# A change to a kernel

A Trainium2 kernel in Tile for eight cores. Each change is traced through the code before it is run; then its result is given, and at the end why.

## The inputs

From the reference program:

~~~python
D_MODEL = 1024
BATCH = 1
SEQ = 512
DEPTH = 1
DEC_BATCH = 1
DEC_SEQ = 512
PAST_LEN = 128
N_HEADS = 8
QK_NOPE_DIM = 128
QK_ROPE_DIM = 64
QK_HEAD_DIM = QK_NOPE_DIM + QK_ROPE_DIM
V_HEAD_DIM = 128
Q_LORA_RANK = 384
KV_LORA_RANK = 256
ATTN_WIDTH = N_HEADS * V_HEAD_DIM
CONV_WIDTH = D_MODEL
CONV_KERNEL = 31
CONV_PAD = (CONV_KERNEL - 1) // 2
ROPE_THETA = 10000.0
Q_BLOCK = 128
EPS = 1e-6
SPLIT_SIZES = (Q_LORA_RANK, KV_LORA_RANK, QK_ROPE_DIM, ATTN_WIDTH, 2 * CONV_WIDTH, CONV_WIDTH, D_MODEL, D_MODEL)
D_IN = Q_LORA_RANK + KV_LORA_RANK + QK_ROPE_DIM + ATTN_WIDTH + 2 * CONV_WIDTH + CONV_WIDTH + D_MODEL + D_MODEL
kernel_name = "hybrid_mla_conformer_gated_encoder"
_drawn_inputs = setup_float32
def setup_float32(seed: int = 0) -> dict:
    key = jax.random.key(0)
    ks = jax.random.split(key, 20)
    f32 = jnp.float32
    def w(k, shape, fan_in):
        return jax.random.normal(k, shape, f32) * (fan_in ** -0.5)
    def gain(k, shape):
        return 1.0 + 0.02 * jax.random.normal(k, shape, f32)
    return {
        "x_prompt": jax.random.normal(ks[0], (BATCH, SEQ, D_MODEL), f32),
        "x_sample": jax.random.normal(ks[1], (DEC_BATCH, DEC_SEQ, D_MODEL), f32),
        "norm_g": gain(ks[2], (DEPTH, D_MODEL)),
        "w_in": w(ks[3], (DEPTH, D_MODEL, D_IN), D_MODEL),
        "q_lora_g": gain(ks[4], (DEPTH, Q_LORA_RANK)),
        "w_uq": w(ks[5], (DEPTH, Q_LORA_RANK, N_HEADS * QK_HEAD_DIM), Q_LORA_RANK),
        "kv_lora_g": gain(ks[6], (DEPTH, KV_LORA_RANK)),
        "w_ukv": w(ks[7], (DEPTH, KV_LORA_RANK, N_HEADS * (QK_NOPE_DIM + V_HEAD_DIM)), KV_LORA_RANK),
        "q_head_g": gain(ks[8], (DEPTH, QK_HEAD_DIM)),
        "k_head_g": gain(ks[9], (DEPTH, QK_HEAD_DIM)),
        "w_o_attn": w(ks[10], (DEPTH, ATTN_WIDTH, D_MODEL), ATTN_WIDTH),
        "dw_kernel": w(ks[11], (DEPTH, CONV_KERNEL, CONV_WIDTH), CONV_KERNEL),
        "dw_bias": 0.02 * jax.random.normal(ks[12], (DEPTH, CONV_WIDTH), f32),
        "conv_ln_g": gain(ks[13], (DEPTH, CONV_WIDTH)),
        "conv_ln_b": 0.02 * jax.random.normal(ks[14], (DEPTH, CONV_WIDTH), f32),
        "w_pw2": w(ks[15], (DEPTH, CONV_WIDTH, D_MODEL), CONV_WIDTH),
        "w_out": w(ks[16], (DEPTH, D_MODEL, D_MODEL), D_MODEL),
    }
def setup_float32(seed=0):
    import zlib
    import numpy as np
    out = dict(_drawn_inputs(seed))
    spreads = {}
    factors = {'norm_g': 8.0,
     'q_lora_g': 8.0,
     'kv_lora_g': 8.0,
     'q_head_g': 8.0,
     'k_head_g': 8.0,
     'dw_bias': 25.884,
     'conv_ln_g': 37.222,
     'conv_ln_b': 38.838}
    for name, (base, spread) in spreads.items():
        noise = np.random.default_rng([zlib.crc32(name.encode()), seed]).standard_normal(out[name].shape)
        drawn = base * np.exp(spread * noise) if base else spread * noise
        out[name] = __import__('jax').numpy.asarray(drawn.astype(out[name].dtype))
    for name, factor in factors.items():
        out[name] = (out[name] * factor).astype(out[name].dtype)
    return out
def setup_inputs():
    return {k: jnp.asarray(v).astype(jnp.bfloat16) for k, v in setup_float32(0).items()}
~~~

## The kernel

This version passes the check below.

~~~python
import contextlib
import math
import numpy as np
import ml_dtypes
import concourse.bass as bass
from concourse.libnrt import PhysicalAddress, get_dma_mask_from_physical, physical_to_logical_core_id
from concourse import mybir
BF = mybir.dt.bfloat16
F32 = mybir.dt.float32
F16 = mybir.dt.float16
I32 = mybir.dt.int32
AF = mybir.ActivationFunctionType
OP = mybir.AluOpType
AX = mybir.AxisListType
ABH = ("core_a", "core_b", "hbm")
GROUPS = [list(range(8))]
EPS = 1e-6
def input_shard_spec():
    return {
        "x_prompt": (None, ABH, None),
        "x_sample": (None, ABH, None),
        "w_uq": (None, None, ABH),
        "w_ukv": (None, None, ABH),
        "dw_kernel": (None, None, ABH),
        "dw_bias": (None, ABH),
    }
def _consts():
    b = ml_dtypes.bfloat16
    mask = np.zeros((128, 32), np.float32)
    for p in range(128):
        mask[p, p % 32] = 0.5
    sel = np.zeros((32, 4, 8), np.float32)
    for s in range(4):
        for i in range(8):
            sel[4 * i + s, s, i] = 1.0
    selp = np.zeros((128, 32), np.float32)
    selp[:32] = sel.reshape(32, 32)
    cb = np.concatenate([mask, selp], axis=1).astype(b)
    half = 32
    inv = 1.0 / (10000.0 ** (np.arange(half, dtype=np.float32) / np.float32(half)))
    ang = np.arange(512, dtype=np.float32)[None, :] * inv.astype(np.float32)[:, None]
    c, s = np.cos(ang).astype(np.float32), np.sin(ang).astype(np.float32)
    ct = np.concatenate([c, c, -s, s], axis=0).astype(np.float16)
    return cb, ct
def kernel(tc, ins, outs):
    nc = tc.nc
    cb_np, ct_np = _consts()
    cb_d = nc.inline_tensor(cb_np, name="cb_const")
    ct_d = nc.inline_tensor(ct_np, name="ct_const")
    w_in = ins["w_in"]
    E = mybir.EngineType
    with tc.sbuf_pool(name="sb", bufs=1) as sb, tc.psum_pool(name="ps", bufs=8) as psp, tc.sbuf_pool(name="tf", bufs=4) as tf, tc.sbuf_pool(name="ab", bufs=3) as ab:
        with contextlib.ExitStack() as order:
            order.enter_context(tc.manual_schedule(engines={E.PE, E.SP, E.DVE, E.Activation}))
            _body(tc, nc, ins, outs, w_in, cb_d, ct_d, sb, psp, tf, ab)
def _body(tc, nc, ins, outs, w_in, cb_d, ct_d, sb, psp, tf, ab):
    def T(name, shape, dt=BF, tag=None):
        return sb.tile(shape, dt, name=name, tag=tag or name)
    def F(name, shape):
        return tf.tile(shape, F32, name=name, tag="f")
    def PS(name):
        return psp.tile([128, 512], F32, name=name, tag="b")
    mm = nc.tensor.matmul
    sp, act, dve, pool = nc.sync, nc.scalar, nc.vector, nc.gpsimd
    wz = T("wz", [128, 512], tag="junk")
    dve.memset(wz[:], 0.0)
    wps = PS("wps")
    for _ in range(6):
        mm(wps[:], lhsT=wz[:, 0:128], rhs=wz[:], start=True, stop=True)
    xs = [T(f"xs{s}", [128, 512]) for s in range(2)]
    for s in range(2):
        sp.dma_start(out=xs[s][:], in_=ins[("x_prompt", "x_sample")[s]][0].rearrange("t (h d) -> (t h) d", h=2))
    pair = T("pair", [128, 64, 2])
    dve.memset(pair[:], 0.0)
    fold = T("fold", [128, 2, 64])
    dve.memset(fold[:], 0.0)
    identt = T("identt", [128, 128])
    dve.memset(identt[:], 0.0)
    for b in range(2):
        pool.affine_select(
            out=pair[:].rearrange("p a b -> p b a"), in_=pair[:].rearrange("p a b -> p b a"), compare_op=OP.not_equal, fill=1.0 / 1024,
            base=-b, pattern=[[0, 2], [-2, 64]], channel_multiplier=1)
    pool.affine_select(out=fold[:], in_=fold[:], compare_op=OP.not_equal, fill=1.0, base=0, pattern=[[-1, 2], [-2, 64]], channel_multiplier=1)
    pool.affine_select(out=identt[:], in_=identt[:], compare_op=OP.not_equal, fill=1.0, base=0, pattern=[[-1, 128]], channel_multiplier=1)
    ident = identt[:]
    gn = T("gn", [8, 128])
    cb = T("cb", [128, 64])
    mask = cb[:, 0:32]
    sel = cb[0:32, 32:64]
    wlat = [T(f"wlat{h}", [128, 4, 768], tag=f"R{h}") for h in range(2)]
    def rows(b, cols):
        return w_in[0, :, cols].rearrange("(j b p) e -> b p j e", j=2, b=4)[b]
    def load_lat(b, lo, hi, at):
        sp.dma_start(out=wlat[b // 2][:, 2 * (b % 2) : 2 * (b % 2) + 2, at : at + hi - lo], in_=rows(b, slice(lo, hi)))
    load_lat(0, 384, 704, 384)
    sp.dma_start(out=gn[:], in_=ins["norm_g"][0].rearrange("(c p) -> c p", p=128))
    for b in range(1, 4):
        load_lat(b, 384, 704, 384)
    for b in range(2):
        load_lat(b, 0, 384, 0)
    dwk = T("dwk", [32, 128])
    dve.memset(dwk[:], 0.0)
    gl = T("gl", [2, 128])
    glq = T("glq", [128, 3])
    gr = T("gr", [2, 128])
    gh = T("gh", [3, 128])
    gln = T("gln", [16, 128])
    pid = nc.sync.partition_id()
    def load_cols(t, col, n):
        sp.dma_start(out=t[:], in_=w_in[0, :, bass.ds(col, n)].rearrange("(c p) e -> p c e", p=128))
    wcab = T("wcab", [128, 8, 2, 128])
    def load_glu(b, gs=(1, 0)):
        for g in gs:
            sp.dma_start(out=wcab[:, 2 * b : 2 * b + 2, g, :], in_=rows(b, bass.ds(pid * 128 + 1728 + 1024 * g, 128)))
    load_glu(0, (1,))
    sp.dma_start(out=cb[:], in_=cb_d[:, :])
    eps1 = T("eps1", [128, 1], F32)
    dve.memset(eps1[:], EPS)
    warm = T("warm", [128, 1], F32)
    act.activation(warm[:], eps1[:], AF.Sqrt)
    ones = T("ones", [128, 128])
    dve.memset(ones[:], 1.0)
    halfm = T("halfm", [128, 128])
    dve.memset(halfm[:], 0.5)
    eps192 = T("eps192", [128, 1], F32)
    dve.memset(eps192[:], 192.0 * EPS)
    junk = T("junk2", [128, 2, 512], tag="sqkn")
    ssa = [T(f"ssa{s}", [128, 1]) for s in range(2)]
    ssd = [T(f"ssd{s}", [128, 1]) for s in range(2)]
    stdx = T("stdx", [128, 2], F32)
    rx = T("rx", [128, 2], F32)
    dx = [T(f"dx{s}", [128, 128]) for s in range(2)]
    gps = PS("gps")
    order = nc.allow_low_precision(reason="quarter-row sums of squares go to the PE")
    order.__enter__()
    for s in range(2):
        act.activation(junk[:, s, 0:256], xs[s][:, 0:256], AF.Square, accum_out=ssa[s][:])
        dve.scalar_tensor_tensor(out=junk[:, s, 256:512], in0=xs[s][:, 256:512], scalar=1.0, in1=xs[s][:, 256:512], op0=OP.mult, op1=OP.mult, accum_out=ssd[s][:])
    dve.tensor_copy(gl[:, 0:1], fold[0:2, 0, 0:1])
    dve.tensor_copy(glq[:, 0:1], fold[:, 0, 0:1])
    dve.tensor_copy(gr[:, 0:1], fold[0:2, 0, 0:1])
    pool.dma_start(out=glq[:], in_=ins["q_lora_g"][0].rearrange("(p c) -> p c", p=128))
    pool.dma_start(out=gl[:], in_=ins["kv_lora_g"][0].rearrange("(c p) -> c p", p=128))
    pool.dma_start(out=dwk[0:31, :], in_=ins["dw_kernel"][0])
    for i, g in enumerate(("q_head_g", "k_head_g")):
        pool.dma_start(out=gr[i : i + 1, 0:64], in_=ins[g][0][128:192].unsqueeze(0))
    order.__exit__(None, None, None)
    for s in range(2):
        for k, t in enumerate((ssa, ssd)):
            mm(gps[:, 8 + s : 9 + s], lhsT=pair[:].rearrange("p a b -> p (a b)"), rhs=t[s][:], start=k == 0, stop=k == 1)
    Gn = T("Gn", [128, 8], F32)
    mm(gps[:, 0:8], lhsT=gn[:], rhs=ident[0:8, 0:8], start=True, stop=True)
    for _ in range(2):
        mm(wps[:], lhsT=wz[:, 0:128], rhs=wz[:], start=True, stop=True)
    act.activation(stdx[:], gps[:, 8:10], AF.Sqrt, bias=eps1[:])
    dve.reciprocal(rx[:], stdx[:])
    for s in range(2):
        dve.tensor_scalar(dx[s][:], fold[:].rearrange("p h t -> p (h t)"), rx[:, s : s + 1], None, op0=OP.mult)
    dve.tensor_copy(Gn[:], gps[:, 0:8])
    for h in range(2):
        act.copy(wlat[h][:, :, 704:736], wlat[h][:, :, 672:704])
        act.copy(wlat[h][:, :, 736:768], wlat[h][:, :, 640:672])
    hown = [T(f"hown{b}", [128, 2, 128]) for b in range(4)]
    hall = [T(f"hall{b}", [128, 2, 8, 128]) for b in range(4)]
    tps = [PS(f"tp{b}") for b in range(4)]
    for s in range(2):
        for b in range(4):
            mm(tps[b][:, s * 128 : s * 128 + 128], lhsT=xs[s][:, b * 128 : b * 128 + 128], rhs=dx[s][:], start=True, stop=True)
    for b in range(4):
        n = 1 if b == 0 else 2
        for h in range(0, 2, n):
            dve.tensor_tensor(
                out=hown[b][:, h : h + n, :].rearrange("p h (s t) -> p h s t", s=2),
                in0=tps[b][:, 0:256].rearrange("p (s h t) -> p h s t", s=2, h=2)[:, h : h + n],
                in1=Gn[:].rearrange("p (h b) -> p b h", h=2)[:, b, h : h + n].unsqueeze(2).unsqueeze(3).to_broadcast([128, n, 2, 64]), op=OP.mult)
        if b == 0:
            dve.tensor_copy(wcab[0:1, 0, 0, 0:1], hown[0][0:1, 0, 0:1])
    load_glu(0, (0,))
    load_glu(1)
    upad = T("upad", [128, 2, 544])
    dve.memset(upad[:], 0.0)
    wga = T("wga", [128, 8, 128])
    wukv = T("wukv", [128, 2, 256])
    wuq3 = T("wuq3", [128, 3, 192])
    wuqr = T("wuqr", [128, 3, 128])
    ct = T("ct", [128, 512], F16)
    wgc = T("wgc", [128, 8, 128])
    wmg = [T(f"wmg{k}", [128, 8, 128]) for k in range(2)]
    lk, stL, lq = PS("lk"), PS("stL"), PS("lq")
    sqL = T("sqL", [128, 5, 128])
    stdL = T("stdL", [128, 2, 128], F32)
    rL = T("rL", [128, 2, 128], F32)
    lat = [T("latk", [128, 3, 128]), T("latq", [128, 3, 128])]
    la = [T("lak", [128, 8, 3, 128], tag="R2"), T("laq", [128, 8, 3, 128], tag="R3")]
    def latmm(pt, base, cs):
        for c in cs:
            for b in range(3):
                mm(pt[:, b * 128 : b * 128 + 128],
                   lhsT=wlat[c // 4][:, c % 4, slice(b, 384, 3) if pt is lq else slice(base + b * 128, base + b * 128 + 128)],
                   rhs=hown[c // 2][:, c % 2, :], start=c == 0 and b == 0, stop=c == 7 and b == 2)
    for c in (0, 2):
        latmm(lk, 384, (c, c + 1))
        latmm(lq, 0, (c, c + 1))
    act.copy(hown[1][0:1, 0, 0:1], hown[1][0:1, 0, 0:1])
    def hallsend(bs):
        with tc.collective(replica_groups=GROUPS, shared_outs=[hall[b][:] for b in bs], sems=2, stream=f"h{bs[0]}") as cc:
            incs = [cc.remote_dma_broadcast_einops(hall[b][:], hown[b][:], remote_sem=cc.sems[k], repeat="R p c t -> S p c R t") for k, b in enumerate(bs)]
            for k, b in enumerate(bs):
                cc.wait_inc(cc.sems[k], incs[k], acquire=[hall[b][:]])
    hallsend((0, 1))
    dve.tensor_copy(wlat[1][0:1, 0, 0:1], hown[1][0:1, 0, 0:1])
    for b in range(2, 4):
        load_lat(b, 0, 384, 0)
    load_glu(2, (1,))
    for i, g in enumerate(("q_head_g", "k_head_g")):
        sp.dma_start(out=gh[i : i + 1, :], in_=ins[g][0][0:128].unsqueeze(0))
    sp.dma_start(out=gh[2:3, :], in_=ins["dw_bias"][0].rearrange("(c p) -> c p", p=128))
    load_glu(2, (0,))
    sp.dma_start(out=gln[0:8, :], in_=ins["conv_ln_g"][0].rearrange("(c p) -> c p", p=128))
    sp.dma_start(out=gln[8:16, :], in_=ins["conv_ln_b"][0].rearrange("(c p) -> c p", p=128))
    latmm(lk, 384, range(4, 8))
    act.activation(sqL[:, 3:5, :], lk[:, 0:256], AF.Square)
    act.copy(lat[0][:, 2, :], lk[:, 256:384])
    GL = T("GL", [128, 5], F32)
    pa = [PS(f"pa{h}") for h in range(2)]
    pb = [PS(f"pb{h}") for h in range(2)]
    def convmm(b, ws=(0, 1)):
        for i in ws:
            pp = (pb, pa)[i]
            for c in (2 * b, 2 * b + 1):
                for h in range(2):
                    mm(pp[h][:], lhsT=wcab[:, c, 1 - i, :], rhs=hall[b][:, c % 2, 4 * h : 4 * h + 4, :], start=c == 0, stop=c == 7)
    convmm(0, (0,))
    for b in range(2):
        mm(stL[:, 128:256], lhsT=ones[:], rhs=sqL[:, 3 + b, :], start=b == 0, stop=b == 1)
    convmm(0, (1,))
    act.activation(stdL[:, 1, :], stL[:, 128:256], AF.Sqrt, scale=1.0 / 256, bias=eps1[:])
    act.copy(hown[2][0:1, 0, 0:1], hown[2][0:1, 0, 0:1])
    dve.reciprocal(rL[:, 1, :], stdL[:, 1, :])
    dve.tensor_copy(wcab[0:1, 6, 1, 0:1], rL[0:1, 1, 0:1])
    load_glu(3)
    dve.tensor_copy(gr[:, 64:96], gr[:, 32:64])
    dve.tensor_copy(gr[:, 96:128], gr[:, 0:32])
    convmm(1)
    kps = PS("kps")
    mm(kps[:, 34:36], lhsT=gl[:], rhs=ident[0:2, 0:2], start=True, stop=True)
    mm(kps[:, 32:34], lhsT=gr[:], rhs=ident[0:2, 0:2], start=True, stop=True)
    mm(kps[:, 64:67], lhsT=gh[:], rhs=ident[0:3, 0:3], start=True, stop=True)
    mm(kps[:, 96:128], lhsT=dwk[:], rhs=ident[0:32, 0:32], start=True, stop=True)
    for s in range(4):
        for j in range(4):
            mm(kps[32 * s : 32 * s + 32, j * 8 : j * 8 + 8], lhsT=dwk[:, 32 * j : 32 * j + 32], rhs=sel[:, s * 8 : s * 8 + 8],
               start=True, stop=True, tile_position=(0, 32 * s))
    kcol = T("kcol", [128, 32])
    dve.tensor_copy(kcol[:], kps[:, 0:32])
    dve.tensor_copy(hown[3][0:1, 0, 0:1], hown[3][0:1, 0, 0:1])
    dve.tensor_copy(wga[0:1, 0, 0:1], hown[3][0:1, 0, 0:1])
    load_cols(wga, pid * 128 + 704, 128)
    sp.dma_start(out=wukv[:], in_=ins["w_ukv"][0].rearrange("(c p) e -> p c e", p=128))
    dve.tensor_copy(GL[:, 3:5], kps[:, 34:36])
    dve.tensor_copy(GL[:, 0:3], glq[:])
    for b in range(2):
        dve.scalar_tensor_tensor(
            out=lat[0][:, b, :], in0=lk[:, b * 128 : b * 128 + 128], scalar=GL[:, 3 + b : 4 + b],
            in1=rL[:, 1, :], op0=OP.mult, op1=OP.mult)
    hallsend((2, 3))
    taps = T("taps", [128, 3], F32)
    dve.tensor_scalar(taps[:], kps[:, 124:127], 0.5, None, op0=OP.mult)
    GR = T("GR", [128, 2], F32)
    dve.tensor_copy(GR[:], kps[:, 32:34])
    GH = T("GH", [128, 19], F32)
    dve.tensor_copy(GH[:, 0:3], kps[:, 64:67])
    gqk = T("gqk", [128, 1], F32)
    dve.tensor_mul(gqk[:], GH[:, 0:1], GH[:, 1:2])
    bias_c = GH[:, 2:3]
    Wt = T("Wt", [128, 32, 32])
    dve.tensor_tensor(
        out=Wt[:], in0=kcol[:].unsqueeze(2).to_broadcast([128, 32, 32]),
        in1=mask.unsqueeze(1).to_broadcast([128, 32, 32]), op=OP.mult)
    dve.tensor_copy(lat[0][0:1, 0, 0:1], lat[0][0:1, 0, 0:1])
    latmm(lq, 0, range(4, 8))
    act.activation(sqL[:, 0:3, :], lq[:, 0:384], AF.Square)
    convmm(2, (0,))
    for b in range(3):
        mm(stL[:, 0:128], lhsT=ones[:], rhs=sqL[:, b, :], start=b == 0, stop=b == 2)
    mm(kps[:, 67:83], lhsT=gln[:], rhs=ident[0:16, 0:16], start=True, stop=True)
    act.activation(stdL[:, 0, :], stL[:, 0:128], AF.Sqrt, scale=1.0 / 384, bias=eps1[:])
    dve.tensor_copy(wuq3[0:1, 0, 0:1], stdL[0:1, 0, 0:1])
    sp.dma_start(out=wuq3[:], in_=ins["w_uq"][0].rearrange("(p c) e -> p c e", p=128))
    dve.tensor_copy(ct[0:1, 0:1], stdL[0:1, 0, 0:1])
    sp.dma_start(out=ct[:], in_=ct_d[:, :])
    dve.reciprocal(rL[:, 0, :], stdL[:, 0, :])
    for b in range(3):
        dve.scalar_tensor_tensor(
            out=lat[1][:, b, :], in0=lq[:, b * 128 : b * 128 + 128], scalar=GL[:, b : b + 1],
            in1=rL[:, 0, :], op0=OP.mult, op1=OP.mult)
    dve.tensor_scalar(GH[:, 3:19], kps[:, 67:83], 0.25, None, op0=OP.mult)
    f2 = lambda ap: ap.rearrange("p b t -> p (b t)")
    with tc.collective(replica_groups=GROUPS, shared_outs=[t[:] for t in la], sems=2, stream="lat") as cc:
        incs = [cc.remote_dma_broadcast_einops(
            la[i][:].rearrange("p r b t -> p r (b t)"), f2(lat[i][:]), remote_sem=cc.sems[i], repeat="R p f -> S p R f") for i in range(2)]
        for i in range(2):
            cc.wait_inc(cc.sems[i], incs[i], acquire=[la[i][:]])
    convmm(2, (1,))
    convmm(3)
    tb = F("tb", [128, 2, 512])
    for h in range(2):
        act.activation(tb[:, h, :], pb[h][:], AF.Tanh, scale=0.5)
    v4 = lambda ap, s: ap.rearrange("p (r s t) -> p r s t", r=4, s=2)[:, :, s, :]
    for s in range(2):
        for h in range(2):
            dve.scalar_tensor_tensor(
                out=upad[:, s, 15 + 256 * h : 15 + 256 * h + 256].rearrange("p (r t) -> p r t", r=4),
                in0=v4(tb[:, h, :], s), scalar=1.0, in1=v4(pa[h][:], s), op0=OP.add, op1=OP.mult)
    U = T("U", [128, 4, 2, 540])
    for j in range(4):
        dve.tensor_copy(U[0:32, j, :, :], upad[32 * j : 32 * j + 32, :, 0:540])
    ckv = T("ckv", [128, 2, 2, 512])
    pool.tensor_copy(ckv[:, 0, :, :].rearrange("p b (r t) -> p b r t", r=8), la[0][:, :, 0:2, 0:64].rearrange("p r b t -> p b r t"))
    for j in range(4):
        for s in range(1, 4):
            eng = (sp, pool)[(3 * j + s) % 2]
            eng.dma_start(out=U[32 * s : 32 * s + 32, j, :, :], in_=upad[32 * j : 32 * j + 32, :, s : s + 540])
    prod = [T(f"prod{s}", [128, 3, 512], F32, tag=f"R{s}") for s in range(2)]
    acc = T("acc", [128, 2, 512], F32, tag="t1")
    def tap(s, k):
        act.activation(prod[s][:, k, :], upad[:, s, 28 + k : 540 + k], AF.Copy, scale=taps[:, k : k + 1])
    def tapsum(s):
        pool.tensor_add(acc[:, s, :], prod[s][:, 0, :], prod[s][:, 1, :])
        pool.tensor_add(acc[:, s, :], acc[:, s, :], prod[s][:, 2, :])
    Tq = T("Tq", [128, 512], F32)
    Tk = T("Tk", [128, 512], F32)
    ga = T("ga", [128, 1024])
    pg = [PS(f"pg{h}") for h in range(2)]
    def gamm(h, cs=range(8)):
        for c in cs:
            mm(pg[h][:], lhsT=wga[:, c // 2 + 4 * (c % 2), :], rhs=hall[c // 2][:, c % 2, 4 * h : 4 * h + 4, :], start=c == 0, stop=c == 7)
    tga = F("tga", [128, 2, 512])
    def gatn(h):
        act.activation(tga[:, h, :], pg[h][:], AF.Tanh, scale=0.5)
    def gael(h):
        dve.scalar_tensor_tensor(out=ga[:, h * 512 : h * 512 + 512], in0=tga[:, h, :], scalar=1.0, in1=pg[h][:], op0=OP.add, op1=OP.mult)
    gamm(0)
    gcs = T("gcs", [128, 8, 128])
    gc = T("gc", [128, 8, 128])
    mgs = T("mgs", [128, 8, 2, 128], F16)
    mg = T("mg", [128, 8, 2, 128], F16)
    gp = {}
    def gmm(w, key, h, cs):
        if (key, h) not in gp:
            gp[(key, h)] = PS(f"pm{key}_{h}")
        for c in cs:
            mm(gp[(key, h)][:], lhsT=w[:, c // 2 + 4 * (c % 2), :], rhs=hall[c // 2][:, c % 2, 4 * h : 4 * h + 4, :], start=c == 0, stop=c == 7)
    def gcunit(h):
        gmm(wgc, "c", h, range(8))
        pp = gp[("c", h)]
        t = ab.tile([128, 512], F32, name="gt", tag="gt")
        act.activation(t[:], pp[:], AF.Tanh, scale=0.5)
        if h:
            att_s(2)
            ln1()
            ln2(0)
            ln2(1)
            return t, pp
        gcel(h, t, pp)
    def gcel(h, t, pp):
        dve.scalar_tensor_tensor(out=f2(gcs[:, 4 * h : 4 * h + 4, :]), in0=t[:], scalar=1.0, in1=pp[:], op0=OP.add, op1=OP.mult)
    def mghalf(n):
        k, h, q = n // 4, n // 2 % 2, n % 2
        gmm(wmg[k], f"m{k}", h, range(4 * q, 4 * q + 4))
    def mga(n):
        k, h = n // 2, n % 2
        act.activation(mgs[:, 4 * h : 4 * h + 4, k, :], gp[(f"m{k}", h)][:].rearrange("p (r t) -> p r t", r=4), AF.Tanh, scale=0.5)
    def gcsend():
        with tc.collective(replica_groups=GROUPS, shared_outs=[gc[:]], sems=1, stream="gc") as cc:
            n = cc.remote_dma_broadcast_einops(gc[:], gcs[:], remote_sem=cc.sems[0], rearrange="R p S f -> S p R f")
            cc.wait_inc(cc.sems[0], n, acquire=[gc[:]])
    def mgsend():
        with tc.collective(replica_groups=GROUPS, shared_outs=[mg[:]], sems=1, stream="mg") as cc:
            n = cc.remote_dma_broadcast_einops(
                mg[:].rearrange("p r b t -> p r (b t)"), mgs[:].rearrange("p r b t -> p r (b t)"),
                remote_sem=cc.sems[0], rearrange="R p S f -> S p R f")
            cc.wait_inc(cc.sems[0], n, acquire=[mg[:]])
    cvs = T("cvs", [128, 8, 2, 64])
    cvr = T("cvr", [128, 8, 128])
    cvp = {}
    def dwconv(s, ts=range(7)):
        if s not in cvp:
            cvp[s] = PS(f"cv{s}")
        cv = cvp[s]
        for i in ts:
            for j in range(4):
                mm(cv[32 * j : 32 * j + 32, :], lhsT=Wt[:, j * 8 + i, :], rhs=U[:, j, s, 4 * i : 4 * i + 512],
                   start=i == 0, stop=i == 6, tile_position=(0, 32 * j))
        if 6 not in ts:
            return
        dve.scalar_tensor_tensor(
            out=cvs[:, :, s, :], in0=cv[:].rearrange("p (r t) -> p r t", r=8), scalar=bias_c,
            in1=acc[:, s, :].rearrange("p (r t) -> p r t", r=8), op0=OP.add, op1=OP.add)
    def cvsend():
        with tc.collective(replica_groups=GROUPS, shared_outs=[cvr[:]], sems=1, stream="cv") as cc:
            n = cc.remote_dma_broadcast_einops(
                cvr[:], cvs[:].rearrange("p r s t -> p r (s t)"), remote_sem=cc.sems[0], rearrange="R p S f -> S p R f")
            cc.wait_inc(cc.sems[0], n, acquire=[cvr[:]])
    kn = T("kn", [128, 2, 512])
    kr = T("kr", [128, 2, 512])
    qn = T("qn", [128, 2, 512])
    qr = T("qr", [128, 2, 512])
    V = T("V", [128, 2, 4, 128])
    kA = T("kA", [128, 2, 512])
    kAs = T("kAs", [128, 2, 512])
    rks = T("rks", [128, 8], F32)
    rkd = nc.dram_tensor("rk_scratch", [1024], F32, kind="Internal")
    sqkr = T("sqkr", [128, 2, 512])
    sqkn = T("sqkn", [128, 2, 512])
    sqq = T("sqq", [128, 2, 512])
    sqr = T("sqr", [128, 2, 512])
    rk = F("rk", [128, 2, 512])
    v3 = lambda ap: ap.rearrange("p (r t) -> p r t", r=8)
    lkv = lambda b, s: la[0][:, :, b, s * 64 : s * 64 + 64]
    lqv = lambda b, s: la[1][:, :, b, s * 64 : s * 64 + 64]
    for s in range(2):
        act.activation(v3(sqkr[:, s, :]), lkv(2, s), AF.Square)
    gatn(0)
    gael(0)
    pk = {}
    qs = PS("qs")
    for s in range(2):
        pk[s] = PS(f"pk{s}")
        for c in range(2):
            mm(v3(pk[s][:]), lhsT=wukv[:, c, 0:128], rhs=lkv(c, s), start=c == 0, stop=c == 1)
        act.activation(sqkn[:, s, :], pk[s][:], AF.Square)
    tap(0, 0)
    tap(0, 1)
    tap(0, 2)
    tap(1, 0)
    tapsum(0)
    dve.tensor_copy(wuqr[:, :, 0:64], wuq3[:, :, 128:192])
    dve.tensor_copy(wuqr[:, :, 64:96], wuq3[:, :, 160:192])
    dve.tensor_copy(wuqr[:, :, 96:128], wuq3[:, :, 128:160])
    dve.tensor_scalar(Tk[:], ct[:], GR[:, 1:2], None, op0=OP.mult)
    dve.tensor_scalar(Tq[:], ct[:], GR[:, 0:1], None, op0=OP.mult)
    gamm(1, range(4))
    def qmm(s):
        pq = PS(f"pq{s}")
        for c in range(3):
            mm(v3(pq[:]), lhsT=wuq3[:, c, 0:128], rhs=lqv(c, s), start=c == 0, stop=c == 2)
        act.activation(sqq[:, s, :], pq[:], AF.Square)
        act.activation(qn[:, s, :], pq[:], AF.Copy, scale=gqk[:])
        pqr = PS(f"pqr{s}")
        for c in range(3):
            mm(v3(pqr[:]), lhsT=wuqr[:, c, :], rhs=lqv(c, s), start=c == 0, stop=c == 2)
        act.activation(sqr[:, s, :], pqr[:], AF.Square)
        dve.tensor_tensor(out=qr[:, s, :], in0=pqr[:], in1=Tq[:], op=OP.mult)
    def stats(base, sa, sbb):
        for s in range(2):
            for b in range(4):
                col = base + s * 4 + b
                mm(qs[:, col : col + 1], lhsT=sa[:, s, b * 128 : b * 128 + 128], rhs=ones[:, 0:1], start=True, stop=False)
                mm(qs[:, col : col + 1], lhsT=sbb[:, s, b * 128 : b * 128 + 128], rhs=halfm[:, 0:1], start=False, stop=True)
    ss8 = T("ss8", [128, 16], F32)
    rst8 = T("rst8", [128, 16], F32)
    u8 = T("u8", [128, 16], F32)
    sclq = rst8[:, 0:8]
    def newton8(o):
        v, r, u = ss8[:, o : o + 8], rst8[:, o : o + 8], u8[:, o : o + 8]
        dve.tensor_scalar(v, qs[:, o : o + 8], 192.0 * EPS, None, op0=OP.add)
        dve.tensor_scalar(r.bitcast(I32), v.bitcast(I32), -0.5, 1597463007.0, op0=OP.mult, op1=OP.add)
        for _ in range(2):
            dve.scalar_tensor_tensor(out=u, in0=r, scalar=-0.5, in1=v, op0=OP.mult, op1=OP.mult)
            dve.tensor_mul(u, u, r)
            dve.scalar_tensor_tensor(out=r, in0=u, scalar=1.5, in1=r, op0=OP.add, op1=OP.mult)
    R192 = math.sqrt(192.0)
    stats(8, sqkn, sqkr)
    gamm(1, range(4, 8))
    gatn(1)
    newton8(8)
    dve.tensor_scalar(rks[:], rst8[:, 8:16], R192, None, op0=OP.mult)
    sp.dma_start(out=rkd[:].rearrange("(b t) -> t b", t=128), in_=rks[:])
    def kAmul(s):
        dve.tensor_tensor(out=v3(kA[:, s, :]), in0=lkv(2, s), in1=v3(Tk[:]), op=OP.mult)
        for h in range(2):
            sp.dma_start(out=kAs[64 * h : 64 * h + 64, s, :], in_=kA[64 * (1 - h) : 64 * (1 - h) + 64, s, :])
    kAmul(0)
    kAmul(1)
    for s in range(2):
        sp.dma_start(out=rk[:, s, :], in_=rkd[512 * s : 512 * s + 512].unsqueeze(0).to_broadcast([128, 512]))
    load_cols(wgc, pid * 128 + 3776, 128)
    for k in range(2):
        load_cols(wmg[k], pid * 128 + 4800 + 1024 * k, 128)
    qmm(0)
    gael(1)
    qmm(1)
    tap(1, 1)
    tap(1, 2)
    tapsum(1)
    pool.tensor_copy(ckv[:, 1, :, :].rearrange("p b (r t) -> p b r t", r=8), la[0][:, :, 0:2, 64:128].rearrange("p r b t -> p b r t"))
    def ksum(s):
        dve.tensor_add(kA[:, s, :], kA[:, s, :], kAs[:, s, :])
    def kfin(s):
        dve.tensor_tensor(out=kn[:, s, :], in0=pk[s][:], in1=rk[:, s, :], op=OP.mult)
        dve.tensor_tensor(out=kr[:, s, :], in0=kA[:, s, :], in1=rk[:, s, :], op=OP.mult)
    def vmm(s):
        pv = PS(f"pv{s}")
        for kc in range(4):
            for c in range(2):
                mm(pv[:, kc * 128 : kc * 128 + 128], lhsT=ckv[:, s, c, kc * 128 : kc * 128 + 128],
                   rhs=wukv[:, c, 128:256], start=c == 0, stop=c == 1)
        act.copy(V[:, s, :, :], pv[:])
    ats = [T(f"ats{s}", [128, 8, 64]) for s in range(2)]
    PTt, Pt, St, dgt, smt, nbt = {}, {}, {}, {}, {}, {}
    def att_s(i):
        s, b = divmod(i, 4)
        St[i] = S = PS(f"S{i}")
        mm(S[:], lhsT=qn[:, s, b * 128 : b * 128 + 128], rhs=kn[:, s, :], start=True, stop=False)
        mm(S[:], lhsT=qr[:, s, b * 128 : b * 128 + 128], rhs=kr[:, s, :], start=False, stop=True)
        mx = ab.tile([128, 1], F32, name="mx", tag="mx")
        dve.reduce_max(mx[:], S[:], axis=AX.X)
        nb = ab.tile([128, 1], F32, name="nb", tag="nb")
        dve.tensor_scalar(nb[:], mx[:], sclq[:, i : i + 1], -1.0, op0=OP.mult, op1=OP.mult)
        nbt[i] = nb
    def att_e(i):
        S, nb = St[i], nbt[i]
        P = ab.tile([128, 512], BF, name="P", tag="P")
        sm = ab.tile([128, 1], F32, name="sm", tag="sm")
        act.activation(P[:], S[:], AF.Exp, bias=nb[:], scale=sclq[:, i : i + 1], accum_out=sm[:])
        Pt[i], smt[i] = P, sm
    def att_d(i):
        rs = ab.tile([128, 1], F32, name="rs", tag="rs")
        dve.reciprocal(rs[:], smt[i][:])
        dg = ab.tile([128, 128], BF, name="dg", tag="dg")
        dve.tensor_scalar(dg[:], ident, rs[:], 0.5, op0=OP.mult, op1=OP.mult)
        dgt[i] = dg
    def att_t(i, eng):
        s, b = divmod(i, 4)
        if b == 0:
            PTt[s] = T(f"PT{s}", [128, 4, 512], tag=("ckv", "U")[s])
        pt = PS(f"pt{i}")
        for kc in range(4):
            mm(pt[:, kc * 128 : kc * 128 + 128], lhsT=Pt[i][:, kc * 128 : kc * 128 + 128], rhs=dgt[i][:], start=True, stop=True)
        o, ii = PTt[s][:, :, b * 128 : b * 128 + 128], pt[:].rearrange("p (k q) -> p k q", k=4)
        if eng is act:
            act.copy(o, ii)
        else:
            dve.tensor_copy(o, ii)
    def att_v(s):
        po = PS(f"po{s}")
        for kc in range(4):
            mm(po[:], lhsT=V[:, s, kc, :], rhs=PTt[s][:, kc, :], start=kc == 0, stop=kc == 3)
        return po
    def att_o(s, po):
        dve.tensor_tensor(
            out=ats[s][:], in0=po[:].rearrange("p (r t) -> p r t", r=8),
            in1=ga[:].rearrange("p (r s t) -> p r s t", r=8, s=2)[:, :, s, :], op=OP.mult)
    ksum(0)
    dwconv(0)
    kfin(0)
    dwconv(1)
    cvsend()
    stats(0, sqq, sqr)
    newton8(0)
    vmm(0)
    att_s(0)
    att_e(0)
    wpw = T("wpw", [128, 8, 1024])
    wo = T("wo", [128, 8, 1024])
    wout = [T(f"wout{b}", [128, 2, 1024], tag=f"R{b}") for b in range(4)]
    def late(t, name, flag):
        for h in range(2):
            dve.tensor_copy(t[0:1, 4 * h, 0:1], flag)
        for h in range(2):
            sp.dma_start(out=t[:, 4 * h : 4 * h + 4, :], in_=ins[name][0, h * 512 : h * 512 + 512, :].rearrange("(c p) e -> p c e", p=128))
    late(wpw, "w_pw2", cvs[0:1, 0, 1, 0:1])
    xc = T("xc", [128, 8, 128], tag="sqkn")
    z = T("z", [128, 8, 128], tag="sqq")
    zw = T("zw", [128, 1024], tag="sqr")
    cvo = T("cvo", [128, 8, 128], tag="sqkr")
    mex = T("mex", [128, 256])
    sqc = T("sqc", [128, 8, 128], tag="junk")
    lns = T("lns", [128, 6], F32)
    lhl = T("lhl", [128, 2])
    zt = F("zt", [128, 8, 128])
    st = {}
    def ln0():
        act.activation(sqc[:], cvr[:], AF.Square)
    def ln1():
        st["pln"] = pln = PS("pln")
        for k, t in enumerate((cvr, sqc)):
            for r in range(8):
                mm(pln[:, k : k + 1], lhsT=t[:, r, :], rhs=ones[:, 0:1], start=r == 0, stop=r == 7)
    def ln2(part):
        pln = st["pln"]
        mean, nv, y, u = [lns[:, k : k + 1] for k in range(4)]
        if part == 0:
            dve.tensor_scalar(mean, pln[:, 0:1], 1.0 / 1024, None, op0=OP.mult)
            dve.scalar_tensor_tensor(out=nv, in0=mean, scalar=0.5, in1=mean, op0=OP.mult, op1=OP.mult)
            dve.scalar_tensor_tensor(out=nv, in0=pln[:, 1:2], scalar=-0.5 / 1024, in1=nv, op0=OP.mult, op1=OP.add)
        elif part == 1:
            dve.tensor_copy(lhl[:, 0:1], mean)
            dve.tensor_scalar(nv, nv, 0.0, -0.5 * EPS, op0=OP.min, op1=OP.add)
            dve.tensor_scalar(y.bitcast(I32), nv.bitcast(I32), -0.5, 519526879.0, op0=OP.mult, op1=OP.add)
        else:
            o = lhl[:, 1:2] if part == 3 else y
            dve.scalar_tensor_tensor(out=u, in0=y, scalar=y, in1=nv, op0=OP.mult, op1=OP.mult)
            dve.scalar_tensor_tensor(out=o, in0=u, scalar=1.5, in1=y, op0=OP.add, op1=OP.mult)
    def ln3():
        plb = PS("plb")
        for k in range(2):
            mm(plb[:, k * 128 : k * 128 + 128], lhsT=lhl[:, k : k + 1].to_broadcast([128, 128]), rhs=ident, start=True, stop=True)
        dve.tensor_copy(mex[:], plb[:, 0:256])
    def ln4(k):
        dve.tensor_tensor(out=xc[:], in0=(cvr, xc)[k][:], in1=mex[:, k * 128 : k * 128 + 128].unsqueeze(1).to_broadcast([128, 8, 128]), op=(OP.subtract, OP.mult)[k])
    def ln5(rs):
        for r in rs:
            (pool if r >= 5 else dve).tensor_scalar(z[:, r, :], xc[:, r, :], GH[:, 3 + r : 4 + r], GH[:, 11 + r : 12 + r], op0=OP.mult, op1=OP.add)
    def ln5b(h):
        act.activation(zt[:, 4 * h : 4 * h + 4, :], z[:, 4 * h : 4 * h + 4, :], AF.Tanh, scale=2.0)
    def ln6():
        dve.scalar_tensor_tensor(out=zw[:], in0=f2(zt[:]), scalar=1.0, in1=f2(z[:]), op0=OP.add, op1=OP.mult)
    def ln7():
        dve.tensor_tensor(out=f2(cvo[:]), in0=zw[:], in1=f2(gc[:]), op=OP.mult)
    t1 = T("t1", [128, 8, 128], F32)
    atr = [T(f"atr{s}", [128, 8, 64]) for s in range(2)]
    merged = [T(f"merged{s}", [128, 8, 64]) for s in range(2)]
    xres = [T(f"xres{s}", [128, 512]) for s in range(2)]
    yct = {}
    def yc(hb, ms=range(4)):
        if hb not in yct:
            yct[hb] = PS(f"yc{hb}")
        yp = yct[hb]
        for m in ms:
            mb = hb * 4 + m
            for c in range(8):
                mm(yp[:, m * 128 : m * 128 + 128], lhsT=wpw[:, c, mb * 128 : mb * 128 + 128], rhs=cvo[:, c, :], start=c == 0, stop=c == 7)
        if 3 not in ms:
            return
        dve.scalar_tensor_tensor(
            out=t1[:, 4 * hb : 4 * hb + 4, :], in0=mg[:, 4 * hb : 4 * hb + 4, 1, :], scalar=1.0,
            in1=yp[:].rearrange("p (m t) -> p m t", m=4), op0=OP.add, op1=OP.mult)
    def atsend(s):
        with tc.collective(replica_groups=GROUPS, shared_outs=[atr[s][:]], sems=1, stream=f"at{s}") as cc:
            n = cc.remote_dma_broadcast_einops(
                atr[s][:], ats[s][:], remote_sem=cc.sems[0], rearrange="R p S f -> S p R f")
            cc.wait_inc(cc.sems[0], n, acquire=[atr[s][:]])
    def ya(s, hbs=range(2)):
        for hb in hbs:
            t2 = F("t2", [128, 4, 64])
            n = 2 if s else 4
            for m in range(0, 4, n):
                yp = PS(f"ya{s}{hb}{m}")
                for i in range(n):
                    mb = hb * 4 + m + i
                    for c in range(8):
                        mm(yp[:, i * 64 : i * 64 + 64], lhsT=wo[:, c, mb * 128 : mb * 128 + 128], rhs=atr[s][:, c, :], start=c == 0, stop=c == 7)
                dve.scalar_tensor_tensor(
                    out=t2[:, m : m + n, :], in0=mg[:, 4 * hb + m : 4 * hb + m + n, 0, s * 64 : s * 64 + 64], scalar=1.0,
                    in1=yp[:, 0 : n * 64].rearrange("p (m t) -> p m t", m=n), op0=OP.add, op1=OP.mult)
                dve.tensor_add(merged[s][:, 4 * hb + m : 4 * hb + m + n, :], t1[:, 4 * hb + m : 4 * hb + m + n, s * 64 : s * 64 + 64], t2[:, m : m + n, :])
    fin = [[T(f"fin{s}{n}", [128, 256]) for n in range(2)] for s in range(2)]
    fall = [[T(f"fall{s}{n}", [128, 8, 256], tag=f"hall{2 * s + n}") for n in range(2)] for s in range(2)]
    fps = {}
    def outmm(s, n, q):
        if (s, n) not in fps:
            fps[(s, n)] = PS(f"fp{s}{n}")
        fp = fps[(s, n)]
        for c in range(4 * q, 4 * q + 4):
            for h in range(2):
                mm(fp[64 * h : 64 * h + 64, 0:256], lhsT=merged[s][:, c, :], rhs=wout[c // 2][:, c % 2, h * 512 + n * 256 : h * 512 + n * 256 + 256],
                   start=c == 0, stop=c == 7, tile_position=(0, 64 * h))
        if q:
            dve.scalar_tensor_tensor(out=fin[s][n][:], in0=fp[:, 0:256], scalar=0.5, in1=xres[s][:, n * 256 : n * 256 + 256], op0=OP.mult, op1=OP.add)
    def outsend():
        pieces = [(s, n) for s in range(2) for n in range(2)]
        flat = [fall[s][n][:] for s, n in pieces]
        with tc.collective(replica_groups=GROUPS, shared_outs=flat, sems=4, stream="out") as cc:
            for arm in tc.SwitchCoreId([mybir.EngineType.Pool, mybir.EngineType.SP, mybir.EngineType.Activation], n=256):
                phys = int(arm) % 128
                me = arm.logical % 8
                chip = {physical_to_logical_core_id(p, arm.node_id_4): p for p in range(phys - phys % 8, phys - phys % 8 + 8)}
                root = chip[arm.logical - me]
                dst = PhysicalAddress.from_phys(root, node_id=arm.node_id_4)
                if me:
                    for k, (s, n) in enumerate(pieces):
                        cc.remote_dma(
                            fall[s][n][:, me, :], fin[s][n][:], remote_sem=cc.sems[k], pid=dst.pnc, routing_id=dst.rid,
                            dma_engine_mask=get_dma_mask_from_physical(phys, root))
                else:
                    cc.wait_entry_barrier(synchronizes=flat)
                    total = sum(get_dma_mask_from_physical(p, root).bit_count() for p in chip.values() if p != root)
                    for k, (s, n) in enumerate(pieces):
                        cc.wait_inc(cc.sems[k], total, acquire=[fall[s][n][:]])
                    for s, n in pieces:
                        rows = outs[s][0].rearrange("(r t) d -> t r d", t=64)
                        for h in range(2):
                            cols = slice(h * 512 + n * 256, h * 512 + n * 256 + 256)
                            pool.dma_start(out=rows[:, 0, cols], in_=fin[s][n][h * 64 : h * 64 + 64, :])
                            (act if s and h else sp).dma_start(out=rows[:, 1:8, cols], in_=fall[s][n][h * 64 : h * 64 + 64, 1:8, :])
    att_s(1)
    att_e(1)
    att_d(0)
    att_d(1)
    gcunit(0)
    ln0()
    ksum(1)
    kfin(1)
    vmm(1)
    def step(i, hook=None):
        if i + 1 < 8:
            att_d(i + 1)
        if i + 2 < 8:
            att_s(i + 2)
        if hook:
            hook()
        att_t(i, act)
        if i + 2 < 8:
            att_e(i + 2)
    gc1 = gcunit(1)
    att_t(0, act)
    att_e(2)
    def loadwout(b, flag):
        dve.tensor_copy(wout[b][0:1, 0, 0:1], flag)
        sp.dma_start(out=wout[b][:], in_=ins["w_out"][0, b * 256 : b * 256 + 256, :].rearrange("(c p) e -> p c e", p=128))
    mghalf(0)
    def h1():
        ln2(2)
        gcel(1, *gc1)
        ln2(3)
    step(1, h1)
    gcsend()
    late(wo, "w_o_attn", gcs[0:1, 7, 0:1])
    mghalf(1)
    step(2)
    mga(0)
    mghalf(2)
    ln3()
    ln4(0)
    step(3, lambda: ln4(1))
    ln5(range(0, 8))
    loadwout(0, mgs[0:1, 0, 0, 0:1])
    loadwout(1, mgs[0:1, 0, 0, 0:1])
    mghalf(3)
    mga(1)
    mghalf(4)
    ln5b(0)
    ln5b(1)
    def h4():
        po0 = att_v(0)
        ln6()
        ln7()
        att_o(0, po0)
    step(4, h4)
    atsend(0)
    mghalf(5)
    mga(2)
    att_d(6)
    att_s(7)
    att_t(5, act)
    att_e(7)
    mghalf(6)
    mghalf(7)
    mga(3)
    yc(0, (0, 1))
    step(6)
    mgsend()
    loadwout(2, mgs[0:1, 7, 1, 0:1])
    loadwout(3, mgs[0:1, 7, 1, 0:1])
    for s in range(2):
        dve.tensor_copy(xres[s][0:1, 0:1], mgs[0:1, 7, 1, 0:1])
        for h in range(2):
            sp.dma_start(out=xres[s][64 * h : 64 * h + 64, :], in_=ins[("x_prompt", "x_sample")[s]][0, :, h * 512 : h * 512 + 512])
    yc(0, (2, 3))
    yc(1)
    step(7)
    ya(0, (0,))
    att_o(1, att_v(1))
    atsend(1)
    ya(0, (1,))
    outmm(0, 0, 0)
    outmm(0, 1, 0)
    outmm(0, 0, 1)
    outmm(0, 1, 1)
    ya(1)
    outmm(1, 0, 0)
    outmm(1, 0, 1)
    outmm(1, 1, 0)
    outmm(1, 1, 1)
    outsend()
~~~

## The check

Each version is built for the chip and then run in the instruction-level simulator with its race detector on. The run must end, and the outputs must be finite and agree with the reference within bounds. A version can fail by a data race, a semaphore race, a deadlock, NaN or inf, wrong values, a read of memory that it has not written, or a refusal by the build. The simulator fills memory that was never written with NaN and refuses most reads of bytes that still belong to an earlier tile. Tile gives a tile its slot at its first write; tiles of one tag take their slots in the order in which the code first writes them, while other ready work may be reordered; a deadlock over slots is found when the kernel is built. The race detector takes semaphore waits and drains, with what follows from them, as order. Queue order serves between TensorE's matmuls and transposes, except in the row-tile case below; on another engine it does not order a compute instruction's write after an earlier compute instruction's read, whatever the distance. It also counts as data races, when nothing orders them, two engines on one PSUM bank and 32-partition quadrant, reads included; two matmuls from different row tiles of one tiling mode into one bank and quadrant; and two Pool instructions in which different Q7 cores both read or both write the same 16 partitions, the cores being counted from each operand's start partition. A wait on an engine's compute instruction covers its earlier compute instructions. Most reads of SBUF or PSUM bytes last written under another tensor's name are refused, padding included.

## Change 1, to the kernel above

~~~diff
--- before.py
+++ after.py
@@ -245,7 +245,6 @@
     kps = PS("kps")
     mm(kps[:, 34:36], lhsT=gl[:], rhs=ident[0:2, 0:2], start=True, stop=True)
     mm(kps[:, 32:34], lhsT=gr[:], rhs=ident[0:2, 0:2], start=True, stop=True)
-    mm(kps[:, 64:67], lhsT=gh[:], rhs=ident[0:3, 0:3], start=True, stop=True)
     mm(kps[:, 96:128], lhsT=dwk[:], rhs=ident[0:32, 0:32], start=True, stop=True)
     for s in range(4):
         for j in range(4):
@@ -269,9 +268,6 @@
     GR = T("GR", [128, 2], F32)
     dve.tensor_copy(GR[:], kps[:, 32:34])
     GH = T("GH", [128, 19], F32)
-    dve.tensor_copy(GH[:, 0:3], kps[:, 64:67])
-    gqk = T("gqk", [128, 1], F32)
-    dve.tensor_mul(gqk[:], GH[:, 0:1], GH[:, 1:2])
     bias_c = GH[:, 2:3]
     Wt = T("Wt", [128, 32, 32])
     dve.tensor_tensor(
@@ -279,6 +275,7 @@
         in1=mask.unsqueeze(1).to_broadcast([128, 32, 32]), op=OP.mult)
     dve.tensor_copy(lat[0][0:1, 0, 0:1], lat[0][0:1, 0, 0:1])
     latmm(lq, 0, range(4, 8))
+    mm(kps[:, 64:67], lhsT=gh[:], rhs=ident[0:3, 0:3], start=True, stop=True)
     act.activation(sqL[:, 0:3, :], lq[:, 0:384], AF.Square)
     convmm(2, (0,))
     for b in range(3):
@@ -294,6 +291,9 @@
         dve.scalar_tensor_tensor(
             out=lat[1][:, b, :], in0=lq[:, b * 128 : b * 128 + 128], scalar=GL[:, b : b + 1],
             in1=rL[:, 0, :], op0=OP.mult, op1=OP.mult)
+    dve.tensor_copy(GH[:, 0:3], kps[:, 64:67])
+    gqk = T("gqk", [128, 1], F32)
+    dve.tensor_mul(gqk[:], GH[:, 0:1], GH[:, 1:2])
     dve.tensor_scalar(GH[:, 3:19], kps[:, 67:83], 0.25, None, op0=OP.mult)
     f2 = lambda ap: ap.rearrange("p b t -> p (b t)")
     with tc.collective(replica_groups=GROUPS, shared_outs=[t[:] for t in la], sems=2, stream="lat") as cc:
@@ -732,9 +732,7 @@
     step(2)
     mga(0)
     mghalf(2)
-    ln3()
-    ln4(0)
-    step(3, lambda: ln4(1))
+    step(3, lambda: (ln3(), ln4(0), ln4(1)))
     ln5(range(0, 8))
     loadwout(0, mgs[0:1, 0, 0, 0:1])
     loadwout(1, mgs[0:1, 0, 0, 0:1])
~~~

### Trace

1. Hunks in order.
 - Hunk 1 removes `mm(kps[:, 64:67], lhsT=gh[:], ...)` from the group that fills the `kps` bank.
 - Hunk 2 removes the `GH[:, 0:3]` copy and `gqk` from DVE, before `Wt`.
 - Hunk 3 puts the `gh` matmul on PE after `latmm(lq, 0, range(4, 8))`.
 - Hunk 4 puts the copy and `gqk` on DVE after the two-operand work on `lat[1]`, before `GH[:, 3:19]`.
 - Hunk 5 moves `ln3()` and `ln4(0)` into the hook of `step(3)`, touching PSUM tag "b" (`plb`, `S5`, `pt3`), `mex`, and `xc` (tag "sqkn").

2. Can the late `gh` matmul damage other columns of `kps`? The remaining early matmuls write 34:36, 32:34, 96:128 and 0:32, each with `start=True, stop=True`. The late one writes 64:67 with `start=True`. The Trainium skill's PSUM page says such a start clears written bits over the bank and quadrants, not data. No `kps` group is open then, so columns awaiting a read keep their values. `lq` is another tile, hence another bank, so its nine-column-group accumulation, closed at c == 7, is untouched.

3. Does it meet DVE in that bank? DVE reads `kps[:, 0:32]`, 34:36, 124:127 and 32:34 before `Wt`. Tile tracks same-bank pairs of two engines, so the PE write waits for the `GR` copy. Could that wait close a cycle? DVE work up to `GR` needs `kps`'s early columns, `lk`, `rL[:, 1, :]`, `glq` and `hown[3]`. All come from PE instructions or loads earlier than the new matmul. None needs `lq`'s second half. The wait ends.

4. Row tiles: `gh` has K=3 from partition 0, `gl` and `gr` K=2, `dwk` K=32, `gln` K=16, all starting at partition 0. No second row position enters the bank, and the column tiles at `(0, 32 * s)` come earlier on the same PE queue.

5. Is anything read before it is written? `bias_c = GH[:, 2:3]` only forms a view; its first reader is `dwconv(0)`, far below. `gqk` is first read in `qmm(0)`; `GH[:, 3:19]` first in `ln5`. The new copy reads 64:67, written after `latmm` and before `convmm(2, (0,))` on PE. PE also writes 67:83 in the same bank, after `convmm(2, (0,))`; DVE, coming later in code, is ordered behind both. `gh` rows 0, 1 and 2 are loaded by SP earlier, under the same name.

6. Does DVE order at hunk 4 hold up anything? The copy follows `stdL`, whose chain is PE `ones` matmuls, ACT Sqrt, DVE reciprocal. The matmul on `gh` precedes that chain on PE. The collective "lat" needs `lat[1]`, already issued. Allocation: `GH` and `gqk` own their tags, and no other tile shares them.

7. Hunk 5, PE order. `step(3, ...)` now runs `att_d(4)`, `att_s(5)`, the hook, `att_t(3)`, `att_e(5)`. First writes become S5, plb, pt3 instead of plb, S5, pt3. Recent tag "b" tiles, numbered: pmc_1 0, S2 1, pln 2, pt0 3, m0_0 4, S3 5, pt1 6, S4 7, pt2 8, m0_1 9, S5 10, plb 11, pt3 12. Even in strict rotation over eight slots, S5 takes pln's, whose last reader was `ln2(0)`; plb takes pt0's, copied by ACT before `att_e(2)`; pt3 takes m0_0's, read by `mga(0)` just before. m0_1 stays live for `mga(1)` and is not asked for until tile 17. No slot wait points forward.

8. Data in the hook: `lhl` columns 0 and 1 come from `ln2(1)` and `ln2(3)`, the latter in `h1` at step 1. `plb` is read by the DVE copy into `mex` before `ln4(0)` and `ln4(1)`, which keep their order. `cvr` was acquired for `ln0`. `xc` takes "sqkn" after `sqkn`'s last reader, `stats(8, ...)`. `ln5` follows the step, as before, so GpSimd's rows 5 to 7 read a finished `xc` and the late `GH` values.

9. Does `att_s(5)` coming first on DVE hurt? Its `mx` and `nb` rotate over three buffers in unchanged order; `att_e(5)` still follows the hook. The lambda returns a tuple that `step` ignores.

10. The arithmetic and all operands are unchanged; only positions move. The riskiest new access is the PE write of `kps[:, 64:67]` behind DVE's reads, closed by Tile's bank tracking and the acyclic order in step 3. The forecast is that it passes.

Verdict before the run: it passes the check (chance of passing: 95 in 100).

### Result

The version passed the check.

## Why change 1 passed

A near version read memory that it had not written, or went out of bounds:

~~~text
concourse.bass_interp.WorkerFailure: Worker process crashed during simulation: 1 (exit code 1), 2 (exit code 1), 3 (exit code 1), 4 (exit code 1), 5 (exit code 1), 6 (exit code 1), 7 (exit code 1), 8 (exit code 1)
Worker 1 raised RuntimeError: Attempt to read data for psum tensor kps_347 (id: 14) accessed memory that's potentially conflicting with
- tp3_222 (line 62, id: 6)
(The other workers' errors are in this exception's `raised`, and on stderr.)
~~~

From that version to this one:

~~~diff
--- before.py
+++ after.py
@@ -269,7 +269,4 @@
     dve.tensor_copy(GR[:], kps[:, 32:34])
     GH = T("GH", [128, 19], F32)
-    dve.tensor_copy(GH[:, 0:3], kps[:, 64:67])
-    gqk = T("gqk", [128, 1], F32)
-    dve.tensor_mul(gqk[:], GH[:, 0:1], GH[:, 1:2])
     bias_c = GH[:, 2:3]
     Wt = T("Wt", [128, 32, 32])
@@ -295,4 +292,7 @@
             out=lat[1][:, b, :], in0=lq[:, b * 128 : b * 128 + 128], scalar=GL[:, b : b + 1],
             in1=rL[:, 0, :], op0=OP.mult, op1=OP.mult)
+    dve.tensor_copy(GH[:, 0:3], kps[:, 64:67])
+    gqk = T("gqk", [128, 1], F32)
+    dve.tensor_mul(gqk[:], GH[:, 0:1], GH[:, 1:2])
     dve.tensor_scalar(GH[:, 3:19], kps[:, 67:83], 0.25, None, op0=OP.mult)
     f2 = lambda ap: ap.rearrange("p b t -> p (b t)")
~~~

The fragile place is the program order of the late `mm(kps[:, 64:67], lhsT=gh[:], ...)` and its reader `dve.tensor_copy(GH[:, 0:3], kps[:, 64:67])`. Tile takes dependencies from program order: a read coded before its write gets no wait on that write, and the write is held behind the read instead. In this version the copy stands after the `lat[1]` loop, hence after the matmul, so it waits for it. `gqk` and `bias_c` are first used later still, in `qmm(0)` and `dwconv(0)`.

The near version kept the copy and `gqk` ahead of `bias_c`, in front of the moved matmul. There columns 64:67 of the slot had not yet been written under `kps`. The message says a read of `kps_347` met bytes of `tp3_222`, the earlier tile in that PSUM space. It does not print the reader, but the two hunks move only these lines, of which the `GH[:, 0:3]` copy alone reads `kps`, and the other early reads of `kps` (0:32, 34:36, 124:127, 32:34) follow their matmuls. In the kernel before the change the `gh` matmul stood ahead of both.

The rule on stale bytes comes from the check's text and the message. On a chip (not run) the near order would likely feed stale `tp3` values into `gqk` and the conv bias.

The trace in hindsight. The forecast was right. Step 5 decided it: `GH[:, 0:3]` is copied after the `gh` matmul, and no consumer stands earlier; the near run fails on exactly that order. Step 2 is false in "its nine-column-group accumulation": `latmm` on `lq` fills three 128-column blocks, 24 matmuls over eight values of `c`, closed at `c == 7 and b == 2`; the separate-bank argument is unaffected. Step 7's thirteen tag "b" tiles, pmc_1 0 to pt3 12, recount correctly, but its strict rotation is only an assumed case. The pass settles, for the build and the simulator, the slot doubt of steps 7 and 9 and the bank-order doubt of step 3.

To carry over. When a matmul that fills part of a shared PSUM tile is moved later, check that every copy of those columns, and whatever is computed from the copy, also stands after it in program order; otherwise a read comes before its write, as in the near version, where the copy met bytes of the slot's former tile.
